# A change to a kernel

A Trainium2 kernel in raw Bass. Each change is traced through the code before it is run; then its result is given, and at the end why.

## The inputs

From the reference program:

~~~python
D_MODEL = 1024
BATCH = 1
SEQ = 1024
DEPTH = 1
DEC_BATCH = 8
DEC_SEQ = 4
PAST_LEN = 8192
PAGE_SIZE = 128
HEAD_DIM = 64
N_HEADS = 8
D_ATTN = N_HEADS * HEAD_DIM
D_CONV = D_MODEL - D_ATTN
CONV_WIDTH = 3
WINDOWS = (128, 512, 2048)
DILATIONS = (1, 4, 16)
MAX_WINDOW = max(WINDOWS)
Q_BLOCK = 128
D_IN = 3 * D_ATTN + 3 * D_CONV
D_FF = -(-8 * D_MODEL // (3 * 256)) * 256
RMS_EPS = 1e-6
ATTN_SCALE = HEAD_DIM ** -0.5
NEG_INF = -1e30
kernel_name = "hymba_longnet_shortconv_step"
_drawn_inputs = setup_inputs
def setup_inputs(seed: int = 0) -> dict:
    key = jax.random.key(seed)
    ks = jax.random.split(key, 16)
    f32 = jnp.float32
    n_buf = min(MAX_WINDOW, PAST_LEN)
    def nrm(k, shape, scale):
        return jax.random.normal(k, shape, f32) * scale
    return {
        'x_prompt': nrm(ks[0], (BATCH, SEQ, D_MODEL), 1.0),
        'x_sample': nrm(ks[1], (DEC_BATCH, DEC_SEQ, D_MODEL), 1.0),
        'state_attn_k': nrm(ks[2], (DEPTH, DEC_BATCH, n_buf, N_HEADS, HEAD_DIM), 1.0),
        'state_attn_v': nrm(ks[3], (DEPTH, DEC_BATCH, n_buf, N_HEADS, HEAD_DIM), 1.0),
        'state_conv': nrm(ks[4], (DEPTH, DEC_BATCH, CONV_WIDTH - 1, D_CONV), 1.0),
        'norm_mix_g': 1.0 + nrm(ks[5], (DEPTH, D_MODEL), 0.01),
        'w_in': nrm(ks[6], (DEPTH, D_MODEL, D_IN), D_MODEL ** -0.5),
        'w_conv': nrm(ks[7], (DEPTH, CONV_WIDTH, D_CONV), CONV_WIDTH ** -0.5),
        'w_out': nrm(ks[8], (DEPTH, D_ATTN + D_CONV, D_MODEL), (D_ATTN + D_CONV) ** -0.5),
        'norm_ffn_g': 1.0 + nrm(ks[9], (DEPTH, D_MODEL), 0.01),
        'w_gate': nrm(ks[10], (DEPTH, D_MODEL, D_FF), D_MODEL ** -0.5),
        'w_up': nrm(ks[11], (DEPTH, D_MODEL, D_FF), D_MODEL ** -0.5),
        'w_down': nrm(ks[12], (DEPTH, D_FF, D_MODEL), D_FF ** -0.5),
        'norm_final_g': 1.0 + nrm(ks[13], (D_MODEL,), 0.01),
    }
def setup_inputs(seed=0):
    import zlib
    import numpy as np
    out = dict(_drawn_inputs(seed))
    spreads = {}
    factors = {'norm_mix_g': 3.827,
     'norm_ffn_g': 39.864,
     'norm_final_g': 30.028,
     'state_attn_k': 2.942,
     'state_attn_v': 3.572}
    for name, (base, spread) in spreads.items():
        noise = np.random.default_rng([zlib.crc32(name.encode()), seed]).standard_normal(out[name].shape)
        drawn = base * np.exp(spread * noise) if base else spread * noise
        out[name] = __import__('jax').numpy.asarray(drawn.astype(out[name].dtype))
    for name, factor in factors.items():
        out[name] = (out[name] * factor).astype(out[name].dtype)
    return out
~~~

## The kernel

This version passes the check below. Parts that the changes do not touch are left out, as marked.

~~~python
from contextlib import ExitStack
import numpy as np
import concourse.bass as bass
from concourse import mybir
F32 = mybir.dt.float32
F32R = mybir.dt.float32r
I32 = mybir.dt.int32
I16 = mybir.dt.int16
ALU = mybir.AluOpType
ACT = mybir.ActivationFunctionType
AX = mybir.AxisListType
P = 128
D = 1024
KT = D // P
PROMPT = 1024
NB, NT = 8, 4
SAMP = NB * NT
TOK = PROMPT + SAMP
NC = 3
CH = TOK // NC
HEADS, HD = 8, 64
DA = HEADS * HD
PAST = 2048
FF = 2816
GROUPS = FF // (2 * P)
EPS = 1e-6
LN2, LN3 = float(np.log(2.0)), float(np.log(3.0))
MASKED = -1e30
SLOPE = [2.0 ** -(h + 1) for h in range(HEADS)]
QK_UNITS, V_UNITS, CONV_UNITS, OUT_UNITS, FFN_UNITS = 8, 4, 12, 8, 6 * GROUPS
UNITS = QK_UNITS + V_UNITS + CONV_UNITS + OUT_UNITS + FFN_UNITS
CONV0 = QK_UNITS + V_UNITS
OUT0 = CONV0 + CONV_UNITS
FFN0 = OUT0 + OUT_UNITS
RING = 3
STAGE = 2
PROWS = 4
QK_JOBS = QK_UNITS * NC
VT = PROMPT // P + 1
V_JOBS = 2 * VT
CONV_JOBS = CONV_UNITS * NC
IN_JOBS = QK_JOBS + V_JOBS + CONV_JOBS
def f32(ap):
    return ap.bitcast(F32)
def build(nc, xT, w, gains, taps, conv_state, state_k, state_v, yT, kT, v_out, conv_tail):
    with ExitStack() as ctx:
        def sb(name, shape, dt=F32):
            return ctx.enter_context(nc.sbuf_tensor(name, shape, dt))
        def sem(name):
            return ctx.enter_context(nc.semaphore(name))
        act_hi = sb("act_hi", [P, KT, TOK], F32R)
        act_lo = sb("act_lo", [P, KT, TOK], F32R)
        pair_hi = sb("pair_hi", [P, 4, TOK], F32R)
        pair_lo = sb("pair_lo", [P, 4, TOK], F32R)
        w_stage = sb("w_stage", [P, STAGE, 1024])
        w_hi = sb("w_hi", [P, RING, 1024], F32R)
# ... lines 57 to 96 left out
        last_hi, last_lo = (t[:, 0:4, :].rearrange("p k t -> p (k t)") for t in (pt_hi, pt_lo))
        silu = work[:, 2112:2112 + 2 * TOK].rearrange("p (f t) -> p f t", f=2)
        q_rows = work[0:SAMP, 3168:3168 + DA]
        h_c = acc_c = work[:, 0:TOK]
# ... lines 101 to 132 left out
        ps = ctx.enter_context(nc.psum_tensor("ps", [P, 8, 512], F32))
        qk_d = nc.dram_tensor("qk_d", [8, P, 2, TOK], F32).ap()
        v_d = nc.dram_tensor("v_d", [HEADS, P, KT, P], F32).ap()
        q_rows_d = nc.dram_tensor("q_rows_d", [SAMP, DA], F32).ap()
# ... lines 137 to 160 left out
        exped, pt_hi_done, low_done, mix_hi = sem("exped"), sem("pt_hi_done"), sem("low_done"), sem("mix_hi")
        h_sq, silu_done, hid_hi = sem("h_sq"), sem("silu_done"), sem("hid_hi")
        dve_chain = sem("dve_chain")
        mean_sq, y_done, lo_done = sem("mean_sq"), sem("y_done"), sem("lo_done")
# ... lines 165 to 171 left out
        h_done, h_ss = sem("h_done"), sem("h_ss")
        hidden, hid_lo, added = sem("hidden"), sem("hid_lo"), sem("added")
        block = ctx.enter_context(nc.Block())
        def norm_slot(which, i):
            return sq6[i % 6] if which == 0 else out32[:, 2 + i % 2, :]
        def cols(c):
            return slice(CH * c, CH * (c + 1))
        @block.sync
        def _(sp):
            def unit(u, slot=None):
                if slot is not None or u >= STAGE:
                    sp.wait_ge(w_split, 2 * (u - STAGE) + 2)
                s = u % STAGE if slot is None else slot
                sp.dma_start(w_stage[:, s, :], w[u]).then_inc(w_in[s], 16)
            unit(0)
# ... lines 187 to 193 left out
            def load_queries(n):
                b, which = divmod(n, 3)
                if which == 1:
                    sp.dma_start(qc, q_rows_d.rearrange("(b t) n -> b t n", b=NB)[b].unsqueeze(1)
                                 .broadcast_to([NT, 32, DA])).then_inc(ld_qc, 16)
                elif which == 2:
                    sp.dma_start(qn, q_rows_d.rearrange("(b t) n -> b (t n)", b=NB)[b].unsqueeze(0)
                                 .broadcast_to([P, NT * DA])).then_inc(ld_qn, 16)
            def load_keys(n):
                b, which = divmod(n, 3)
                if n >= 3:
                    sp.wait_ge(key_used, n + 1)
# ... lines 206 to 258 left out
            for p in range(4):
                for n in range(4):
                    if p < 3 and KEYS_EARLY + 4 * p + n + 3 < 3 * NB:
                        load_keys(KEYS_EARLY + 4 * p + n + 3)
                        load_queries(KEYS_EARLY + 4 * p + n + 3)
                    if n < 3 and 16 + 3 * p + n < OUT0 + 1 + STAGE:
                        unit(16 + 3 * p + n)
            sp.wait_ge(key_sum, 3 * NB)
# ... lines 267 to 276 left out
            def load_head(hh, tile):
                r = slice(HD * hh, HD * hh + HD)
                s = st_in[hh]
                for half in range(2):
                    d = slice(HD * half, HD * half + HD)
                    sp.dma_start(f32(st_q[hh][d]), qk_d[tile, r, half, 0:PROMPT]).then_inc(s, 16)
                    sp.dma_start(f32(st_khi[hh][d]), qk_d[4 + tile, r, 0, 0:PROMPT]).then_inc(s, 16)
                    sp.dma_start(f32(st_klo[hh][d]), qk_d[4 + tile, r, 1, 0:PROMPT]).then_inc(s, 16)
                sp.dma_start(f32(st_v[hh]), v_d[2 * tile + hh]).then_inc(s, 16)
# ... lines 286 to 303 left out
            for i in range(NC * KT):
                c, k = divmod(i, KT)
                sp.wait_ge(y_done, 2 * NC * KT + i + 1)
                sp.dma_start(yT[:, k, cols(c)], res[:, k, cols(c)]).then_inc(y_out, 16)
# ... lines 308 to 313 left out
        def _(pool):
# ... lines 315 to 317 left out
            chain(pool.affine_select(out=ident[:, :], in_=ident[:, :], compare_op=ALU.not_equal, fill=1.0,
                                     base=0, pattern=[[-1, P]], channel_multiplier=1))
            def split(u, slot, stage, arrived, released, hi=None, lo=None):
                pool.wait_ge(w_in[stage], arrived)
                if released is not None:
                    pool.wait_ge(job_done, released)
                    pool.tensor_tensor(gate_cell[:, 0:1], ones[:, 0:1], ones[:, 0:1], ALU.mult)
                hi, lo = (w_hi[:, slot, :], w_lo[:, slot, :]) if hi is None else (hi, lo)
                pool.tensor_copy(hi, w_stage[:, stage, :]).then_inc(w_split, 1)
                pool.wait_ge(w_split, 2 * u + 1)
                pool.tensor_tensor(lo, w_stage[:, stage, :], f32(hi), ALU.subtract).then_inc(w_split, 1)
            def straight(u):
                if u in (CONV0 - 1, UNITS - 1):
                    split(u, None, u % STAGE, 16 * (u // STAGE + 1), None, last_hi, last_lo)
                    return
                split(u, u % RING, u % STAGE, 16 * (u // STAGE + 1), jobs_through(u - RING) if u >= RING else None)
            straight(0)
            chain(pool.iota(age_i[:, :], pattern=[[-1, 1024]], base=896, channel_multiplier=1))
            for t in range(NT):
                q = slice(32 * t, 32 * t + 32)
                chain(pool.iota(age_cls_i[q, 0:3], pattern=[[-16, 3]], base=2048, channel_multiplier=-48))
                chain(pool.iota(age_cls_i[q, 3:6], pattern=[[-4, 3]], base=512, channel_multiplier=-12))
            chain(pool.iota(age_near_i[:, :], pattern=[[1, NT]], base=128, channel_multiplier=-1))
            chain(pool.iota(age_self_i[:, :, :], pattern=[[1, NT], [4, NB]], base=0, channel_multiplier=-1))
            chain(pool.affine_select(out=age_self_i[:, :, :], in_=age_self_i[:, :, :], compare_op=ALU.is_ge,
                                     fill=-1.0, base=0, pattern=[[0, NT], [-4, NB]], channel_multiplier=1))
            chain(pool.affine_select(out=age_self_i[:, :, :], in_=age_self_i[:, :, :], compare_op=ALU.is_ge,
                                     fill=-1.0, base=3, pattern=[[0, NT], [4, NB]], channel_multiplier=-1))
            chain(pool.memset(head_mask[:, :, :], 0.0))
            for t in range(NT):
                chain(pool.affine_select(out=head_mask[:, :, :], in_=head_mask[:, :, :],
                                         compare_op=ALU.not_equal, fill=1.0, base=-8 * t,
                                         pattern=[[-1, HEADS], [0, HD]], channel_multiplier=1))
            chain(pool.memset(sel_t[:, :], 1.0))
            chain(pool.affine_select(out=sel_t[:, :], in_=sel_t[:, :], compare_op=ALU.is_ge, fill=0.0,
                                     base=0, pattern=[[-8, NT]], channel_multiplier=1))
            pool.affine_select(out=sel_t[:, :], in_=sel_t[:, :], compare_op=ALU.is_ge, fill=0.0,
                               base=7, pattern=[[8, NT]], channel_multiplier=-1).then_inc(made, 1)
            straight(1)
            straight(2)
            for i in range(1, NC * KT, 2):
                c, k = divmod(i, KT)
                pool.wait_ge(hi_done, i + 1)
                pool.tensor_tensor(act_lo[:, k, cols(c)], norm_slot(0, i), f32(act_hi[:, k, cols(c)]),
                                   ALU.subtract).then_inc(pool_lo, 1)
            for u in range(3, OUT0 + 1):
                straight(u)
            def normalise(it, s):
                it, back, s = lagged(it, s)
                n = P * (s % KT + 1)
                if s % KT >= POOL_TILE:
                    pool.wait_ge(rec_done, 16 * it + s + 1 - 16 * back)
                    pool.tensor_tensor(prow[s % PROWS][:, 0:n], prow[s % PROWS][:, 0:n],
                                       row_rec[:, s % 4:s % 4 + 1].broadcast_to([P, n]),
                                       ALU.mult).then_inc(pool_normed, 1)
            def tick(it, s, first=False, last=False):
                if in_range(s - 1, first, last):
                    normalise(it, s - 1)
            for s in range(16):
                tick(0, s, first=True)
            with pool.Fori(1, 4) as it:
                for s in range(16):
                    tick(it, s)
            tick(4, 0, last=True)
            pool.wait_ge(pv_done, 4 * HEADS)
            for u in range(OUT0 + 1, FFN0 + 16):
                straight(u)
            with pool.Fori(0, 4) as it:
                for s in range(12):
                    u = FFN0 + 16 + s
                    split(12 * it + u, u % RING, u % STAGE, 96 * it + 16 * (u // STAGE + 1),
                          72 * it + jobs_through(u - RING))
            straight(UNITS - 2)
            straight(UNITS - 1)
            for j, (n, c) in enumerate(LAST_ORDER):
                pool.wait_ge(h_sq, NC * KT + j + 1)
                if n == 0:
                    pool.tensor_copy(ssum[:, cols(c)], sq6[j % 6]).then_inc(last_ss, 1)
                else:
                    pool.wait_ge(last_ss, j)
                    pool.tensor_tensor(ssum[:, cols(c)], ssum[:, cols(c)], sq6[j % 6], ALU.add).then_inc(last_ss, 1)
        @block.tensor
        def _(pe):
            def unit_ready(u):
                pe.wait_ge(w_split, 2 * u + 2)
            def three_pass(out, unit_slot, k, wcols, rhs_hi, rhs_lo, first, last):
                hi, lo = w_hi[:, unit_slot, wcols], w_lo[:, unit_slot, wcols]
                pe.matmul(out, hi, rhs_hi, start=first, stop=False)
                pe.matmul(out, hi, rhs_lo, start=False, stop=False)
                return pe.matmul(out, lo, rhs_hi, start=False, stop=last)
            def tile_job(bank, c, slot):
                for k in range(KT):
                    mm = three_pass(ps[:, bank, 0:CH], slot, k, slice(P * k, P * k + P),
                                    act_hi[:, k, cols(c)], act_lo[:, k, cols(c)], k == 0, k == KT - 1)
                mm.then_inc(job_done, 1)
            pe.wait_ge(made, 1)
            for k in range(KT):
                pe.wait_ge(sq_done, k + 1)
                for c in range(NC):
                    mm = pe.matmul(ps[:, c, 0:CH], ones[:, :], sq[k % 2][:, cols(c)], start=(k == 0), stop=(k == KT - 1))
                mm.then_inc(ss_done, 1)
            pe.wait_ge(mean_sq, NC)
            for j, (n, c) in enumerate(QK_ORDER):
                unit_ready(n)
                if n == 0:
                    pe.wait_ge(lo_done, KT // 2 * (c + 1))
                    pe.wait_ge(pool_lo, KT // 2 * (c + 1))
                if j >= 6:
                    pe.wait_ge(job_copied, j - 5)
                tile_job(j % 6, c, n % RING)
                if j == Q_ROWS_JOB:
                    pe.wait_ge(new_kept, 4)
                    for m in range(4):
                        mm = pe.transpose(ps[0:SAMP, 6, P * m:P * m + P], q_s[:, m, :], ident[:, :])
                    mm.then_inc(q_turned, 1)
            pe.wait_ge(new_kept, 8)
            for odd in range(2):
                if odd:
                    pe.wait_ge(self_scores, 1)
# ... lines 437 to 473 left out
            for p in range(4):
                for kind in range(3):
                    n = 3 * p + kind
                    unit_ready(CONV0 + n)
                    for c in range(NC):
                        j = QK_JOBS + V_JOBS + NC * n + c
                        pe.wait_ge(job_copied, j - (2 if n % 3 == 0 else 5))
                        tile_job(3 * (kind % 2) + c, c, n % RING)
                        if p == 3 and NC * kind + c in MAXIMA_BEHIND:
                            new_maxima(MAXIMA_BEHIND.index(NC * kind + c))
            pe.wait_ge(job_copied, IN_JOBS)
            def to_channels(b):
                pe.wait_ge(ob_done, b + 1)
                for n in range(4):
                    mm = pe.matmul(ps[:, 0, 32 * n + 4 * b:32 * n + 4 * b + 4], o_b[:, P * n:P * n + P],
                                   sel_t[:, :], start=True, stop=True)
                mm.then_inc(new_turned, 1)
# ... lines 491 to 514 left out
            def scores(it, s):
                it, back, s = lagged(it, s)
                hh, i = divmod(s, KT)
                if i == 0:
                    pe.wait_ge(st_in[hh], 112 * it + 112 * (1 - back))
                if not (is_first(it, back) and s < 2):
                    pe.wait_ge(biased, 16 * it + s - 1 - 16 * back)
                q = st_q[hh][:, P * i:P * i + P]
                for half, width in score_blocks(i):
                    kc = slice(512 * half, 512 * half + width)
                    out = ps[:, 2 * (s % 2) + half, 0:width]
                    pe.matmul(out, q, st_khi[hh][:, kc], start=True, stop=False)
                    mm = pe.matmul(out, q, st_klo[hh][:, kc], start=False, stop=True)
                mm.then_inc(scored, 1)
            def turn(it, s):
# ... lines 530 to 532 left out
                for f, (fs, bank, k0, nk) in enumerate(FILLS):
                    if fs != s:
                        continue
                    if not (is_first(it, back) and f < 3):
                        pe.wait_ge(pt_lo_done, 24 * it + f - 2 - 24 * back)
                    for k in range(nk):
# ... lines 539 to 541 left out
            def values(it, s):
                it, back, s = lagged(it, s)
                u = s // 2
                hh, i = divmod(s, KT)
                pe.wait_ge(pt_lo_done, 24 * it + fills_through(s) - 24 * back)
                if not (is_first(it, back) and u == 0):
                    pe.wait_ge(o_sum, 8 * it + u - 8 * back)
                for k in range(i + 1):
# ... lines 550 to 554 left out
            def tick(it, s, first=False, last=False):
                if (s - VALUES_LAG) % 2 == 1 and in_range(s - VALUES_LAG, first, last):
                    values(it, s - VALUES_LAG)
                if in_range(s - TURN_LAG, first, last):
                    turn(it, s - TURN_LAG)
                if not last:
                    scores(it, s)
# ... lines 562 to 572 left out
            def sum_of_squares(which, c):
                pe.wait_ge((h_ss, last_ss)[which], chunk_end(which, c))
                if which == 0 and c == 2:
                    pe.wait_ge(mean_sq, NC + 1)
                bank = 6 + c % 2 if which == 0 else c
                pe.matmul(ps[:, bank, 0:CH], ones[:, :], ssum[:, cols(c)], start=True, stop=True).then_inc(ss_all, 1)
            for j, (n, c) in enumerate(OUT_ORDER):
# ... lines 580 to 582 left out
                for k in range(KT):
                    hi, lo = (act_hi, act_lo) if k < 4 else (pair_hi, pair_lo)
                    mm = three_pass(ps[:, j % 6, 0:CH], (OUT0 + n) % RING, k, slice(P * k, P * k + P),
                                    hi[:, k % 4, cols(c)], lo[:, k % 4, cols(c)], k == 0, k == KT - 1)
# ... lines 587 to 589 left out
            def gate_up(it, g, first=False):
                if first:
                    for i, (n, c) in enumerate(FIRST_GATES):
                        if n == 0:
                            pe.wait_ge(lo_done, LOWS + KT * (c + 1))
                        unit_ready(FFN0 + n)
                        tile_job(3 * n + c, c, (FFN0 + n) % RING)
                        if i == 0:
                            sum_of_squares(0, 2)
                for n in range(2 if first else 0, 4):
                    u = FFN0 + n if first else FFN0 + 6 * g - 2 + n
                    unit_ready(12 * it + u)
                    for c in range(NC):
# ... lines 603 to 608 left out
            def down(it, g, last=False):
                u0 = UNITS - 2 if last else FFN0 + 6 * (g + 1) + 2
                unit_ready(u0 + 1 if last else 12 * it + u0 + 1)
                pe.wait_ge(hid_lo, 12 * it + 6 * g + 6)
                if last:
                    pe.wait_ge(added, NC * KT * (GROUPS - 1))
                else:
                    pe.wait_ge(hidden, 12 * it + 6 * (g + 1) + 1)
                for i in range(NC * KT):
                    n, c = LAST_ORDER[i] if last else divmod(i, NC)
                    if i >= 2:
                        if last:
# ... lines 621 to 623 left out
                    for f in range(2):
                        hi, lo = (last_hi, last_lo) if last and f else (w_hi[:, (u0 + f) % RING], w_lo[:, (u0 + f) % RING])
                        hi, lo = hi[:, P * n:P * n + P], lo[:, P * n:P * n + P]
                        out = ps[:, 6 + i % 2, 0:CH]
                        x_hi, x_lo = (t[:, 2 * (g % 2) + f, cols(c)] for t in (pair_hi, pair_lo))
                        pe.matmul(out, hi, x_hi, start=(f == 0), stop=False)
                        pe.matmul(out, hi, x_lo, start=False, stop=False)
                        mm = pe.matmul(out, lo, x_hi, start=False, stop=(f == 1))
                    mm.then_inc(job_done, 1)
                    if last and i in LAST_SUMS_BEHIND:
                        sum_of_squares(1, LAST_SUMS_BEHIND.index(i))
                if last:
# ... lines 636 to 643 left out
        def _(act):
            def copy(out, in_):
                return act.activation(out, in_, ACT.Copy)
            def take_root(which, c):
                act.wait_ge(mean_sq, NC * which + c + 1)
                act.activation(rstd[:, cols(c)], rstd[:, cols(c)], ACT.Sqrt).then_inc(root, 1)
            def normal_hi(which, c):
                for k in range(KT):
                    i = KT * c + k
                    act.wait_ge(y_done, NC * KT * which + i + 1)
                    copy(act_hi[:, k, cols(c)], norm_slot(which, i)).then_inc(hi_done, 1)
# ... lines 655 to 698 left out
            def exponentials(it, s):
                act.wait_ge(biased, 16 * it + s + 1)
                n = P * (s % KT + 1)
                act.activation(prow[s % PROWS][:, 0:n], prow[s % PROWS][:, 0:n], ACT.Exp, scale=-1.0,
                               bias=row_neg[:, s % 4:s % 4 + 1],
                               accum_out=row_sum[:, s % 4:s % 4 + 1]).then_inc(exped, 1)
            def high(it, s):
                it, back, s = lagged(it, s)
                u = s // 2
                for f, (fs, bank, k0, nk) in enumerate(FILLS):
                    if fs != s:
                        continue
                    act.wait_ge(turned, 24 * it + f + 1 - 24 * back)
                    if not (is_first(it, back) and u < 2):
                        act.wait_ge(pv_done, 8 * it + u - 1 - 8 * back)
                    copy(pts_hi[u % 2][:, k0:k0 + nk, P * (s % 2):P * (s % 2) + P],
                         ps[:, bank, 0:P * nk].rearrange("p (k t) -> p k t", k=nk)).then_inc(pt_hi_done, 1)
            def lower_half(it, s):
                it, back, s = lagged(it, s)
                u = s // 2
                act.wait_ge(pv_done, 8 * it + u + 1 - 8 * back)
                if not (is_first(it, back) and u < 2):
                    act.wait_ge(o_sum, 8 * it + u - 1 - 8 * back)
                copy(o_low[u % 2], ps[HD:P, 7, 0:256]).then_inc(low_done, 1)
            def outputs(it, s):
                it, back, s = lagged(it, s)
                u = s // 2
                r = slice(HD * (u // 4), HD * (u // 4) + HD)
                act.wait_ge(o_sum, 8 * it + u + 1 - 8 * back)
                copy(act_hi[r, it - back, 256 * (u % 4):256 * (u % 4) + 256], o32[u % 2][r]).then_inc(mix_hi, 1)
            def tick(it, s, first=False, last=False):
                if not last:
                    exponentials(it, s)
                if (s - HALF_LAG) % 2 == 1 and in_range(s - HALF_LAG, first, last):
                    lower_half(it, s - HALF_LAG)
                if in_range(s - HIGH_LAG, first, last):
                    high(it, s - HIGH_LAG)
                if (s - MIX_LAG) % 2 == 1 and in_range(s - MIX_LAG, first, last):
                    outputs(it, s - MIX_LAG)
# ... lines 738 to 744 left out
            def square(which, j):
                n, c = H_ORDERS[which][j]
                act.wait_ge(h_done, NC * KT * which + j + 1)
                if j >= 6:
                    act.wait_ge((h_ss, last_ss)[which], j - 5)
                act.activation(sq6[j % 6], res[:, n, cols(c)], ACT.Square).then_inc(h_sq, 1)
# ... lines 751 to 757 left out
            def gates(it, g, first=False):
                job = OUT_JOB0 + 24 if first else 72 * it + FFN_JOB0 + 36 * g
                for i in range(6):
                    f, c = FIRST_GATES[i] if first else divmod(i, NC)
                    act.wait_ge(job_done, job + i + 1)
                    if not first:
                        act.wait_ge(hid_lo, 12 * it + 6 * (g - 1) + i + 1)
                    act.activation(silu[:, f, cols(c)], ps[:, 3 * f + c, 0:CH], ACT.Silu).then_inc(silu_done, 1)
                for i in range(6):
                    f, c = divmod(i, NC)
                    act.wait_ge(hidden, 12 * it + 6 * g + i + 1)
                    if not first:
                        act.wait_ge(job_done, job)
                    copy(pair_hi[:, 2 * (g % 2) + f, cols(c)], silu[:, f, cols(c)]).then_inc(hid_hi, 1)
            gates(0, 0, first=True)
            with act.Fori(0, 5) as it:
# ... lines 774 to 781 left out
        def _(dve):
            chain = Chain(dve, dve_chain)
            def count_steps(out, age, age_i, n_i, a, b, scale):
                yield chain(dve.tensor_copy(age, age_i))
                yield chain(dve.tensor_scalar(n_i, age_i, 3, None, ALU.bitwise_and))
                yield chain(dve.tensor_scalar(b, n_i, 0.0, None, ALU.is_equal))
                yield chain(dve.scalar_tensor_tensor(a, age, 512.0, b, ALU.is_le, ALU.mult))
                yield chain(dve.scalar_tensor_tensor(a, age, 128.0, a, ALU.is_le, ALU.add))
                yield chain(dve.tensor_scalar(n_i, age_i, 15, None, ALU.bitwise_and))
                yield chain(dve.tensor_scalar(b, n_i, 0.0, None, ALU.is_equal))
                yield chain(dve.scalar_tensor_tensor(b, age, 2048.0, b, ALU.is_le, ALU.mult))
                yield chain(dve.tensor_tensor(a, a, b, ALU.add))
# ... lines 794 to 799 left out
            def count_log(*args):
                for _ in count_steps(*args):
                    pass
            def mean_square(which, c):
                if which == 0:
                    dve.wait_ge(ss_done, KT)
                else:
                    dve.wait_ge(ss_all, NC * (which - 1) + c + 1)
                bank = 6 + c % 2 if which == 1 else c
                dve.tensor_scalar(rstd[:, cols(c)], ps[:, bank, 0:CH], 1.0 / D, EPS, ALU.mult, ALU.add).then_inc(mean_sq, 1)
            def normal(which, c, k, dst):
                if k == 0:
                    dve.wait_ge(root, NC * which + c + 1)
                    chain(dve.reciprocal(rstd[:, cols(c)], rstd[:, cols(c)]))
                dve.scalar_tensor_tensor(dst, res[:, k, cols(c)], g_sb[:, which, k:k + 1], rstd[:, cols(c)],
                                         ALU.mult, ALU.mult).then_inc(y_done, 1)
            def norm(which, c):
                def low(i):
                    k = i % KT
                    if which == 0 and k % 2:
                        return
                    dve.wait_ge(hi_done, NC * KT * which + i + 1)
                    dve.tensor_tensor(act_lo[:, k, cols(c)], norm_slot(which, i), f32(act_hi[:, k, cols(c)]),
                                      ALU.subtract).then_inc(lo_done, 1)
                for k in range(KT):
                    i = KT * c + k
                    if which == 0 and i >= 6:
                        dve.wait_ge((lo_done, pool_lo)[k % 2], i // 2 - 2)
                    elif which and i >= 2:
                        dve.wait_ge(lo_done, LOWS + i - 1)
                    normal(which, c, k, norm_slot(which, i))
                    if k >= 1:
                        low(i - 1)
                low(KT * c + KT - 1)
            dve.wait_ge(consts_in, 48)
            for c in range(NC):
# ... lines 836 to 839 left out
            def low_part(j, hi, lo, src, wait):
                dve.wait_ge(part_hi, wait)
                dve.tensor_tensor(lo, src, f32(hi), ALU.subtract).then_inc(part_lo, 1)
            def keys(n):
                b, which = divmod(n, 3)
                if which < 2:
                    k_blk, ld = ((k_far, ld_far), (k_mid, ld_mid))[which]
# ... lines 847 to 866 left out
            for j in range(QK_JOBS + V_JOBS):
                dve.wait_ge(job_copied, j + 1)
                src, hl = out32[:, j % 2, :], out_hl[:, j % 2, :]
                if j < QK_JOBS:
                    n, c = QK_ORDER[j]
                    if c == NC - 1:
                        keep, scale = (q_s, HD ** -0.5) if n < 4 else (k_s, 1.0)
                        dve.tensor_scalar(keep[:, n % 4, :], src[:, CH - SAMP:CH], scale, None,
                                          ALU.mult).then_inc(new_kept, 1)
                    hi, lo = hl[:, 0:CH], hl[:, CH:2 * CH]
                else:
                    vb, tt = divmod(j - QK_JOBS, VT)
                    src = src[:, 0:256].rearrange("p (h d) -> p h d", h=4)
                    parts = hl[:, 0:512].rearrange("p (h s d) -> p h s d", h=4, s=2)
                    hi, lo = parts[:, :, 0, :], parts[:, :, 1, :]
                if j >= QK_JOBS and tt == VT - 1:
                    dve.tensor_copy(v_s[:, 256 * vb:256 * vb + 256],
                                    out32[0:SAMP, j % 2, 0:256]).then_inc(part_lo, 1)
# ... lines 885 to 899 left out
            def new_tokens_shift():
# ... lines 901 to 907 left out
                for s, age, cnt, n in ((s_cls, age_cls, cnt_cls, P), (s_near, age_near, cnt_near, P),
                                       (s_self, age_self, cnt_self, SAMP)):
                    a3 = age[:, :].unsqueeze(2) if s is not s_self else age[:, :].rearrange("p (t b) -> p t b", t=NT)
                    c3 = cnt[:, :].unsqueeze(2) if s is not s_self else cnt[:, :].rearrange("p (t b) -> p t b", t=NT)
                    for h in range(HEADS):
                        view = s[:, :, :, h]
# ... lines 914 to 930 left out
                own = s_self[:, :, :, :].rearrange("p t b h -> p (t b h)")
                chain(dve.tensor_tensor(near, near, ps[:, 6, 0:256], ALU.subtract))
                chain(dve.tensor_tensor(own, own, ps[0:SAMP, 6, 0:256], ALU.subtract))
                for t in range(NT):
                    q = slice(32 * t, 32 * t + 32)
                    v = s_cls[q, :, :, :].rearrange("p j b h -> p j (b h)")
                    ins = dve.tensor_tensor(v, v, ps[q, 6, 64 * t:64 * t + 64].unsqueeze(1).broadcast_to([32, 6, 64]),
                                            ALU.subtract)
                    if t < NT - 1:
                        chain(ins)
                ins.then_inc(shifted, 1)
            for p in range(4):
# ... lines 943 to 953 left out
                for k in range(3):
                    w_k = taps_sb[:, p, k:k + 1]
                    for acc, u in ((acc_c[:, 0:PROMPT], u_c[:, k:k + PROMPT]), (acc_s, u_s[:, :, k:k + NT])):
                        if k == 0:
                            chain(dve.tensor_scalar(acc, u, w_k, None, ALU.mult))
                        else:
                            chain(dve.scalar_tensor_tensor(acc, u, w_k, acc, ALU.mult, ALU.add))
# ... lines 961 to 966 left out
                chain(dve.tensor_tensor(y_c, acc_c, b_c, ALU.mult))
                chain(dve.tensor_copy(pair_hi[:, p, :], y_c))
                dve.tensor_tensor(pair_lo[:, p, :], y_c, f32(pair_hi[:, p, :]), ALU.subtract).then_inc(conv_free, 1)
            dve.wait_ge(conv_free, 5)
            dve.wait_ge(new_exp, 10)
# ... lines 972 to 981 left out
            for b in range(NB):
# ... lines 983 to 988 left out
                for _ in range(2):
                    next(tables, None)
            dve.wait_ge(new_turned, NB)
            dve.tensor_copy(o_s, ps[:, 0, 0:P]).then_inc(new_mixed, 1)
# ... lines 993 to 995 left out
            dve.tensor_tensor(act_lo[:, 0:4, PROMPT:TOK], o4, f32(act_hi[:, 0:4, PROMPT:TOK]),
                              ALU.subtract).then_inc(new_mixed, 1)
            dve.wait_ge(new_mixed, 2)
            def head_bias(hh):
                chain(dve.scalar_tensor_tensor(bias_h[hh], age_f, neg8slope[:, 0:1], count8, ALU.mult, ALU.add))
                chain(dve.tensor_scalar(neg8slope[:, :], neg8slope[:, :], 0.5, None, ALU.mult))
            def reciprocals(it, s):
                it, back, s = lagged(it, s)
                dve.wait_ge(exped, 16 * it + s + 1 - 16 * back)
                dve.reciprocal(row_rec[:, s % 4:s % 4 + 1], row_sum[:, s % 4:s % 4 + 1]).then_inc(rec_done, 1)
            def biased_scores(it, s):
                hh, i = divmod(s, KT)
                n = P * (i + 1)
                dve.tensor_tensor_reduce(
                    prow[s % PROWS][:, 0:n],
                    ps[:, 2 * (s % 2):2 * (s % 2) + 2, :].rearrange("p a b -> p (a b)")[:, 0:n],
                    bias_h[hh][:, 896 - P * i:1024], -HD ** -0.5, 3e38, ALU.add, ALU.min,
                    row_neg[:, s % 4:s % 4 + 1]).then_inc(biased, 1)
            def normalise(it, s):
                it, back, s = lagged(it, s)
                n = P * (s % KT + 1)
                if s % KT >= POOL_TILE:
                    return
                dve.wait_ge(rec_done, 16 * it + s + 1 - 16 * back)
                dve.tensor_scalar(prow[s % PROWS][:, 0:n], prow[s % PROWS][:, 0:n], row_rec[:, s % 4:s % 4 + 1], None,
                                  ALU.mult).then_inc(normed, 1)
            def low_probs(it, s):
                it, back, s = lagged(it, s)
                u = s // 2
                for f, (fs, bank, k0, nk) in enumerate(FILLS):
                    if fs != s:
                        continue
                    dve.wait_ge(pt_hi_done, 24 * it + f + 1 - 24 * back)
                    qs = slice(P * (s % 2), P * (s % 2) + P)
                    dve.tensor_tensor(pts_lo[u % 2][:, k0:k0 + nk, qs],
                                      ps[:, bank, 0:P * nk].rearrange("p (k t) -> p k t", k=nk),
                                      f32(pts_hi[u % 2][:, k0:k0 + nk, qs]), ALU.subtract).then_inc(pt_lo_done, 1)
            def outputs(it, s):
                it, back, s = lagged(it, s)
                u = s // 2
                r = slice(HD * (u // 4), HD * (u // 4) + HD)
                if not (is_first(it, back) and u < 2):
                    dve.wait_ge(mix_lo, 8 * it + u - 1 - 8 * back)
                dve.wait_ge(low_done, 8 * it + u + 1 - 8 * back)
                dve.tensor_tensor(o32[u % 2][r], ps[0:HD, 7, 0:256], o_low[u % 2], ALU.add).then_inc(o_sum, 1)
            def mixed(it, s):
                it, back, s = lagged(it, s)
                u = s // 2
                r = slice(HD * (u // 4), HD * (u // 4) + HD)
                qs = slice(256 * (u % 4), 256 * (u % 4) + 256)
                dve.wait_ge(mix_hi, 8 * it + u + 1 - 8 * back)
                dve.tensor_tensor(act_lo[r, it - back, qs], o32[u % 2][r], f32(act_hi[r, it - back, qs]),
                                  ALU.subtract).then_inc(mix_lo, 1)
            def tick(it, s, first=False, last=False):
                if not last:
                    if s % KT == BIAS_TICK:
                        head_bias((s // KT + 1) % 2)
                    dve.wait_ge(scored, 16 * it + s + 1)
                    if not (first and s < PROWS):
                        back = 1 if s < PROWS else 0
                        dve.wait_ge(turned, 24 * it + fills_through((s - PROWS) % 16) - 24 * back)
                if in_range(s - 1, first, last):
                    reciprocals(it, s - 1)
                if not last:
                    biased_scores(it, s)
                if (s - SUM_LAG) % 2 == 1 and in_range(s - SUM_LAG, first, last):
                    outputs(it, s - SUM_LAG)
                if in_range(s - 1, first, last):
                    normalise(it, s - 1)
                if in_range(s - LOW_LAG, first, last):
                    low_probs(it, s - LOW_LAG)
                if (s - MIX_LOW_LAG) % 2 == 1 and in_range(s - MIX_LOW_LAG, first, last):
                    mixed(it, s - MIX_LOW_LAG)
            head_bias(0)
            for s in range(16):
                tick(0, s, first=True)
            with dve.Fori(1, 4) as it:
                start = chain.loop(it - 1, HEAD_CHAIN, 3)
                for s in range(16):
                    tick(it, s)
                chain.end(start)
            for s in range(LAST_TICKS):
                tick(4, s, last=True)
            def add_product(which, j):
                n, c = H_ORDERS[which][j]
                dve.wait_ge(job_done, (OUT_JOB0, LAST_JOB0)[which] + j + 1)
                if which == 0:
                    dve.wait_ge(x2_in[n], 16)
                bank = j % 6 if which == 0 else 6 + j % 2
                dve.tensor_tensor(res[:, n, cols(c)], ps[:, bank, 0:CH], res[:, n, cols(c)],
                                  ALU.add).then_inc(h_done, 1)
            def add_squares(j):
                n, c = OUT_ORDER[j]
                dve.wait_ge(h_sq, j + 1)
                if n == 0:
                    dve.tensor_copy(ssum[:, cols(c)], sq6[j % 6]).then_inc(h_ss, 1)
                else:
                    dve.wait_ge(h_ss, OUT_ORDER.index((n - 1, c)) + 1)
                    dve.tensor_tensor(ssum[:, cols(c)], ssum[:, cols(c)], sq6[j % 6], ALU.add).then_inc(h_ss, 1)
            for j in range(NC * KT):
                add_product(0, j)
                if j >= 1:
                    add_squares(j - 1)
                if j in SUMS_BEHIND:
                    mean_square(1, SUMS_BEHIND.index(j))
                    norm(1, SUMS_BEHIND.index(j))
            add_squares(NC * KT - 1)
            mean_square(1, 2)
            norm(1, 2)
            def hidden_of(it, g, first=False):
                job = OUT_JOB0 + 24 + 6 if first else 72 * it + FFN_JOB0 + 36 * g + 6
                def low(i):
                    f, c = divmod(i, NC)
                    dve.wait_ge(hid_hi, 12 * it + 6 * g + i + 1)
                    dve.tensor_tensor(pair_lo[:, 2 * (g % 2) + f, cols(c)], silu[:, f, cols(c)],
                                      f32(pair_hi[:, 2 * (g % 2) + f, cols(c)]), ALU.subtract).then_inc(hid_lo, 1)
                for i in range(6):
                    f, c = divmod(i, NC)
                    dve.wait_ge(job_done, job + i + 1)
                    dve.wait_ge(silu_done, 12 * it + 6 * g + (FIRST_GATES.index((f, c)) if first else i) + 1)
                    dve.tensor_tensor(silu[:, f, cols(c)], ps[:, 3 * f + c, 0:CH], silu[:, f, cols(c)],
                                      ALU.mult).then_inc(hidden, 1)
                    if i >= 1:
                        low(i - 1)
                low(5)
            hidden_of(0, 0, first=True)
            with dve.Fori(0, 5) as it:
                for g in (1, 2):
                    hidden_of(it, g)
                    for i in range(NC * KT):
                        n, c = divmod(i, NC)
                        dve.wait_ge(job_done, 72 * it + FFN_JOB0 + 36 * g + 12 + i + 1)
                        dve.tensor_tensor(res[:, n, cols(c)], ps[:, 6 + i % 2, 0:CH], res[:, n, cols(c)],
                                          ALU.add).then_inc(added, 1)
            tiles = []
            for j in range(NC * KT):
                add_product(1, j)
                if tiles:
                    normal(2, *tiles.pop(0))
                if j - 1 in LAST_SUMS_BEHIND:
                    c = LAST_SUMS_BEHIND.index(j - 1)
                    mean_square(2, c)
                    tiles += [(c, k, res[:, k, cols(c)]) for k in range(KT)]
            for tile in tiles:
                normal(2, *tile)
            mean_square(2, 2)
            for k in range(KT):
                normal(2, 2, k, res[:, k, cols(2)])
class Chain:
    def __init__(self, eng, sem):
        self.eng, self.sem, self.base, self.n = eng, sem, 0, 0
    def __call__(self, ins):
        ins.then_inc(self.sem, 1)
        self.n += 1
        self.eng.wait_ge(self.sem, self.base + self.n)
    def loop(self, it, per, turns):
        self.base, self.per, self.turns = it * per, per, turns
        return self.n
    def end(self, start):
        assert self.n - start == self.per, (self.n - start, self.per)
        self.base, self.n = 0, start + self.per * self.turns
QK_ORDER = [(n, c) for c in range(NC) for n in (0, 1)] + [(n, c) for n in range(2, QK_UNITS) for c in range(NC)]
OUT_ORDER = [(n, c) for n in range(OUT_UNITS - 3) for c in range(NC)] + [
    (n, c) for c in range(NC) for n in range(OUT_UNITS - 3, OUT_UNITS)]
LAST_ORDER = [(n, c) for c in range(NC) for n in range(KT)]
FIRST_GATES = [(f, c) for c in range(NC) for f in range(2)]
H_ORDERS = [OUT_ORDER, LAST_ORDER]
Q_ROWS_JOB = 13
KEYS_EARLY = 12
FIRST_KEYS_BEHIND = [7, 8, 9]
KEYS_BEHIND = [18 + 2 * n for n in range(KEYS_EARLY)]
MAXIMA_BEHIND = [4, 5, 6]
HEAD_CHAIN = 2 * 2
TURN_LAG, VALUES_LAG = 3, 5
HIGH_LAG, HALF_LAG, MIX_LAG = 1, 3, 4
LOW_LAG, SUM_LAG, MIX_LOW_LAG = 2, 4, 6
LAST_TICKS = MIX_LOW_LAG + 1
BIAS_TICK = 1
POOL_TILE = 2
OUT_JOB0 = IN_JOBS
FFN_JOB0 = OUT_JOB0 + 24 + 12 - 36
LAST_JOB0 = OUT_JOB0 + 24 + 12 + 36 * (GROUPS - 1)
LOWS = NC * KT // 2
SUMS_BEHIND = [18, 22]
LAST_SUMS_BEHIND = [11, 19]
def chunk_end(which, c):
    return max(j for j, (n, cc) in enumerate(H_ORDERS[which]) if cc == c) + 1
def jobs_through(u):
    if u < QK_UNITS:
        return QK_ORDER.index((u, NC - 1)) + 1
    if u < CONV0:
        return QK_JOBS + VT * ((u - QK_UNITS) // 2 + 1)
    if u < OUT0:
        return QK_JOBS + V_JOBS + NC * (u - CONV0 + 1)
    if u < FFN0:
        return IN_JOBS + OUT_ORDER.index((u - OUT0, NC - 1)) + 1
    if u < FFN0 + 2:
        return IN_JOBS + len(OUT_ORDER) + FIRST_GATES.index((u - FFN0, NC - 1)) + 1
    if u < FFN0 + 4:
        return IN_JOBS + NC * (u - OUT0 + 1)
    g, s = divmod(u - FFN0 - 4, 6)
    base = OUT_JOB0 + 24 + 12 + 36 * g
    return base + (NC * (s + 1) if s < 4 else 36)
def parts_before(j):
    return sum(1 for i in range(j % 2, j, 2) if not (i >= QK_JOBS and (i - QK_JOBS) % VT == VT - 1))
def rows_before(j):
    return sum(1 for i in range(j % 2, j, 2) if i >= QK_JOBS // 2)
PARTS_STORED = [parts_before(QK_JOBS + V_JOBS), parts_before(QK_JOBS + V_JOBS + 1)]
ROWS_STORED = [rows_before(QK_JOBS + V_JOBS), rows_before(QK_JOBS + V_JOBS + 1)]
def fills():
    out = []
    for s in range(2 * KT):
        i = s % KT
        if i < 4:
            out.append((s, 0, i + 1))
        else:
            out += [(s, 0, 4), (s, 4, i - 3)]
    return [(s, 4 + f % 3, k0, n) for f, (s, k0, n) in enumerate(out)]
FILLS = fills()
def lagged(it, s):
    return it, (1 if s < 0 else 0), s % 16
def is_first(it, back):
    return isinstance(it, int) and it - back == 0
def in_range(s, first, last):
    return s >= 0 if first else s < 0 if last else True
def norstd_through(s):
    return sum(1 for i in range(s + 1) if (i % KT >= POOL_TILE) == (s % KT >= POOL_TILE))
def fills_through(s):
    return sum(1 for f in FILLS if f[0] <= s)
def score_blocks(i):
    n = P * (i + 1)
    return [(0, max(256, n))] if n <= 512 else [(0, 512), (1, max(256, n - 512))]
def weight_units(w_in, w_out, w_gate, w_up, w_down):
    def tile(w, c):
        return w[:, c:c + P].reshape(KT, P, P).transpose(1, 0, 2).reshape(P, 1024)
    def wide(w, c, half):
        return w[512 * half:512 * half + 512, c:c + 256].reshape(4, P, 256).transpose(1, 0, 2).reshape(P, 1024)
    def gates(g):
        return [tile(w_gate, 256 * g), tile(w_gate, 256 * g + P), tile(w_up, 256 * g), tile(w_up, 256 * g + P)]
    def downs(g):
        return [w_down[256 * g + P * f:256 * g + P * f + P, :] for f in range(2)]
    units = [tile(w_in, P * n) for n in range(8)]
    units += [wide(w_in, 2 * DA + 256 * vb, half) for vb in range(2) for half in range(2)]
    for p in range(4):
        units += [tile(w_in, 3 * DA + off + P * p) for off in (0, 2 * (D - DA), D - DA)]
    units += [tile(w_out, P * n) for n in range(KT)]
    units += gates(0)
    for g in range(1, GROUPS):
        units += gates(g) + downs(g - 1)
    units += downs(GROUPS - 1)
    return np.ascontiguousarray(np.stack(units))
def kernel(x_prompt, x_sample, state_attn_k, state_attn_v, state_conv, norm_mix_g, w_in, w_conv, w_out,
# ... lines 1248 to 1265 left out
    args = [nc.dram_tensor(f"in_{n}", v.shape, F32, kind="ExternalInput").ap() for n, v in arrays.items()]
    args += [nc.dram_tensor(f"out_{n}", s, F32, kind="ExternalOutput").ap() for n, s in outs.items()]
# ... lines 1268 to 1273 left out
    tail = tail.transpose(2, 1, 0).reshape(18, D - DA)
    return (a(y[:PROMPT])[None], a(y[PROMPT:]).reshape(NB, NT, D),
            a(k[:PROMPT])[None, None], a(v[:PROMPT])[None, None], a(tail[:2])[None, None],
            a(k[PROMPT:]).reshape(1, NB, NT, HEADS, HD), a(v[PROMPT:]).reshape(1, NB, NT, HEADS, HD),
            a(tail[2:]).reshape(1, NB, 2, D - DA))
~~~

## The check

Each version is built for the chip and then run in the instruction-level simulator with its race detector on. The run must end, and the outputs must be finite and agree with the reference within bounds. A version can fail by a data race, a semaphore race, a deadlock, NaN or inf, wrong values, a read of memory that it has not written, or a refusal by the build. The simulator fills memory that was never written with NaN and refuses most reads of bytes that still belong to an earlier tile.

## Change 1, to the kernel above

~~~diff
--- before.py
+++ after.py
@@ -379,15 +379,27 @@
                 for s in range(16):
                     tick(it, s)
             tick(4, 0, last=True)
+            def hidden_low(it, u):
+                g, half = lows_behind(u)
+                if g is None:
+                    return
+                for i in range(NC * half, NC * half + NC):
+                    f, c = divmod(i, NC)
+                    pool.wait_ge(hid_hi, 12 * it + 6 * g + i + 1)
+                    pool.tensor_tensor(pair_lo[:, 2 * (g % 2) + f, cols(c)], silu[:, f, cols(c)],
+                                       f32(pair_hi[:, 2 * (g % 2) + f, cols(c)]), ALU.subtract).then_inc(hid_lo, 1)
             pool.wait_ge(pv_done, 4 * HEADS)
             for u in range(OUT0 + 1, FFN0 + 16):
                 straight(u)
+                hidden_low(0, u)
             with pool.Fori(0, 4) as it:
                 for s in range(12):
                     u = FFN0 + 16 + s
                     split(12 * it + u, u % RING, u % STAGE, 96 * it + 16 * (u // STAGE + 1),
                           72 * it + jobs_through(u - RING))
+                    hidden_low(it, u)
             straight(UNITS - 2)
+            hidden_low(0, UNITS - 2)
             straight(UNITS - 1)
             for j, (n, c) in enumerate(LAST_ORDER):
                 pool.wait_ge(h_sq, NC * KT + j + 1)
@@ -1104,20 +1116,12 @@
             norm(1, 2)
             def hidden_of(it, g, first=False):
                 job = OUT_JOB0 + 24 + 6 if first else 72 * it + FFN_JOB0 + 36 * g + 6
-                def low(i):
-                    f, c = divmod(i, NC)
-                    dve.wait_ge(hid_hi, 12 * it + 6 * g + i + 1)
-                    dve.tensor_tensor(pair_lo[:, 2 * (g % 2) + f, cols(c)], silu[:, f, cols(c)],
-                                      f32(pair_hi[:, 2 * (g % 2) + f, cols(c)]), ALU.subtract).then_inc(hid_lo, 1)
                 for i in range(6):
                     f, c = divmod(i, NC)
                     dve.wait_ge(job_done, job + i + 1)
                     dve.wait_ge(silu_done, 12 * it + 6 * g + (FIRST_GATES.index((f, c)) if first else i) + 1)
                     dve.tensor_tensor(silu[:, f, cols(c)], ps[:, 3 * f + c, 0:CH], silu[:, f, cols(c)],
                                       ALU.mult).then_inc(hidden, 1)
-                    if i >= 1:
-                        low(i - 1)
-                low(5)
             hidden_of(0, 0, first=True)
             with dve.Fori(0, 5) as it:
                 for g in (1, 2):
@@ -1196,6 +1200,11 @@
     g, s = divmod(u - FFN0 - 4, 6)
     base = OUT_JOB0 + 24 + 12 + 36 * g
     return base + (NC * (s + 1) if s < 4 else 36)
+def lows_behind(u):
+    if u < FFN0 + 5:
+        return None, None
+    g, s = divmod(u - FFN0 - 5, 6)
+    return (g, s) if s < 2 else (None, None)
 def parts_before(j):
     return sum(1 for i in range(j % 2, j, 2) if not (i >= QK_JOBS and (i - QK_JOBS) % VT == VT - 1))
 def rows_before(j):
~~~

### Trace

1. The diff, hunk by hunk.
 - Pool: new `hidden_low(it, u)`. It reads `silu` and `pair_hi`, writes `pair_lo[:, 2*(g%2)+f, cols(c)]`, waits on `hid_hi` and increments `hid_lo`.
 - Pool: calls to it after each `straight(u)` for u in 25..FFN0+15, after each `split` in the `Fori(0, 4)`, and once after `straight(UNITS - 2)`.
 - Vector: `low(i)` and its calls leave `hidden_of`, together with the vector engine's `hid_hi` waits.
 - Module level: new `lows_behind(u)`, which maps a unit to a group and a half.

2. Constants. GROUPS = 2816/256 = 11, so FFN_UNITS = 66. QK, V, CONV and OUT give 8+4+12+8 = 32, so FFN0 = 32, OUT0 = 24, UNITS = 98. By `weight_units`, gates(0) are units 32..35. For g from 1 to 10, gates(g) start at 36+6(g-1) and downs(g-1) follow. Thus gates(10) are 90..93, downs(9) are 94 and 95, downs(10) are 96 and 97.

3. Operands of the new instruction. `pool.tensor_tensor` takes two SBUF inputs and an SBUF output, `work` columns and `pair_*` tiles. The Trainium skill's PSUM page bars GpSimd from PSUM; no operand here is there. The shape is the one that the vector engine used, [P, 344]. `f32(pair_hi...)` is a bitcast and `pair_lo` is F32R as before. Legal.

4. Who writes what the new instruction reads? `silu[:, f, cols(c)]` is multiplied in place by the vector engine, `.then_inc(hidden, 1)`. Scalar waits `act.wait_ge(hidden, 12 * it + 6 * g + i + 1)` and copies into `pair_hi`, `.then_inc(hid_hi, 1)`. Pool waits `hid_hi` at `12 * it + 6 * g + i + 1`. For g=0, i=0 that is 1; for i=5 it is 6. Both reads are ordered after their writers through that chain.

5. Is `silu` overwritten while Pool still reads it? Scalar's next-group Silu has `act.wait_ge(hid_lo, 12 * it + 6 * (g - 1) + i + 1)`: for g=1, i=0 it needs 1, which now comes from the Pool instruction that read that block. The vector engine's next in-place multiply waits `silu_done`, which follows that Silu. Removing the vector engine's own `hid_hi` waits leaves no gap there, since that chain still passes through `hid_lo`.

6. Is `pair_lo` overwritten while the tensor engine still reads it? Group 2 reuses slot 0, read by the down product of group 0. Scalar's copy into `pair_hi` for g≥1 waits `act.wait_ge(job_done, job)` with job = FFN_JOB0+36g. For g=2 that is OUT_JOB0+72, the end of group 0's 24 down jobs after 36+12. Pool's write follows `hid_hi`, hence that count. For g=0 the previous readers are the output-projection jobs; `hidden` needs `job_done` above OUT_JOB0+30, and the Trainium skill states that matmuls complete in program order. Closed.

7. Does Pool block itself at the first trip? lows_behind(37) = divmod(0, 6) = (0, 0) and lows_behind(38) = (0, 1). Before the first lows, splits 36 and 37 are done. The lows need `hid_hi` 1..3, from `hidden` 1..3, from group 0's up jobs on units 34 and 35. Those units are split already. Split 38 needs jobs_through(35) = IN_JOBS+36, also group 0 only. The printed start of `down` for group 0 waits `hid_lo` ≥ 6, met after unit 38, and `hidden` ≥ 7, from gates(1), units 36..39. Split 39 needs jobs_through(36) = OUT_JOB0+39, the first tile of gates(1), which does not depend on `hid_lo` 4..6 in any printed line. No cycle is seen.

8. Second trip. Unit 43 waits jobs_through(40) = OUT_JOB0+72, all down jobs of group 0. Those need the vector engine's adds, which follow hidden_of for group 1; its `silu_done` 7..12 needs `hid_lo` 1..6, all present. Then lows for group 1, `hid_hi` 7..12, come behind units 43 and 44. `gates(1)` copies need only `job_done` OUT_JOB0+36. The chain moves.

9. The `Fori`. u = 48+s: u-37 = 11..22. s=1 gives 12 → (2, 0), s=2 → (2, 1), s=7 gives 18 → (3, 0), s=8 → (3, 1). With 12*it added, it=0 covers groups 2 and 3, it=1 groups 4 and 5, it=2 groups 6 and 7, it=3 groups 8 and 9. The waits are 12*3+18+1 = 55 up to 60 for group 9. With groups 0 and 1 before the loop, `hid_lo` stands at 60.

10. Which call handles group 10? It needs lows_behind = (10, 0) and (10, 1), that is u = 37+60 = 97 and u = 98. The only call left is `hidden_low(0, UNITS - 2)`, u = 96. 96-37 = 59, divmod(59, 6) = (9, 5), and s = 5 is not below 2, so lows_behind returns (None, None). The function returns with no instruction. Nothing is called for 97, and 98 does not exist. Does any other engine still increment `hid_lo`? The removed `low` was the vector engine's only source, and the printed lines hold no other. Lines are left out of the scalar and tensor sections, but `hid_lo` is the lows' count there, waited on rather than raised in what is printed. The total is 60.

11. Who needs more than 60? Scalar's gates for group 10 need at most 60: 12*4+6*1+6. That Silu, the vector engine's `hidden` 61..66 and the `hid_hi` 61..66 copies can finish. The tensor engine's last down has `pe.wait_ge(hid_lo, 12 * it + 6 * g + 6)`. The call is left out, but its group is 10 in whichever split of it and g is used: 6*10+6 = 66. With 60 reached, that wait never passes.

12. Consequences. Without the last down, `add_product(1, 0)` waits on `job_done` LAST_JOB0+1 for ever. Scalar's `square` waits on `h_done`, and Pool, past `straight(UNITS - 1)`, sits at `pool.wait_ge(h_sq, NC * KT + 1)`. SP waits on `y_done`. No later Pool instruction would raise `hid_lo`.

13. Weighing. Accesses before that point are ordered by `hid_hi`, `hid_lo` and `job_done`, so no earlier race is forecast. The missing six lows of group 10 are certain on every schedule and stop the run at 60 against 66. Forecast: deadlock in the last down product.

Verdict before the run: it deadlocks (chance of passing: 3 in 100).

### Result

The version deadlocked.

~~~text
DeadlockException: Deadlock detected!
simulate(): machine quiescent with 24 timeline(s) still parked — deadlock:
  core 0 I-1402: parked on SemWait { wait: SyncWait { sync_type: semaphore, id: 161, ant_name: Some("h_sq"), wait_mode: sem_ge_imm, wait_value: Some(25), wait_reg: None }, receive_overhead_ns: 35 }
  core 0 I-632: parked on SemWait { wait: SyncWait { sync_type: semaphore, id: 166, ant_name: Some("y_done"), wait_mode: sem_ge_imm, wait_value: Some(49), wait_reg: None }, receive_overhead_ns: 0 }
  core 0 I-6413: parked on SemWait { wait: SyncWait { sync_type: semaphore, id: 188, ant_name: Some("hid_lo"), wait_mode: sem_ge_imm, wait_value: Some(66), wait_reg: None }, receive_overhead_ns: 12 }
  core 0 I-7642: parked on SemWait { wait: SyncWait { sync_type: semaphore, id: 185, ant_name: Some("h_done"), wait_mode: sem_ge_imm, wait_value: Some(25), wait_reg: None }, receive_overhead_ns: 8 }
  core 0 I-9636: parked on SemWait { wait: SyncWait { sync_type: semaphore, id: 142, ant_name: Some("job_done"), wait_mode: sem_ge_imm, wait_value: Some(475), wait_reg: None }, receive_overhead_ns: 7 }
[cut]
~~~

## Trying a fix

Steps 10 and 11 found this. The tensor engine is parked on `hid_lo` 66, with 60 reached: `hidden_low(0, UNITS - 2)` selects no group. Vector's `job_done` 475, scalar's `h_done` 25, Pool's `h_sq` 25 and SP's `y_done` 49 follow from it; the message is cut.

~~~diff
--- before.py
+++ after.py
@@ -400,6 +400,7 @@
                     hidden_low(it, u)
             straight(UNITS - 2)
-            hidden_low(0, UNITS - 2)
             straight(UNITS - 1)
+            hidden_low(0, UNITS - 1)
+            hidden_low(0, UNITS)
             for j, (n, c) in enumerate(LAST_ORDER):
                 pool.wait_ge(h_sq, NC * KT + j + 1)
~~~

`lows_behind(97)` and `lows_behind(98)` give (10, 0) and (10, 1), so six lows wait on `hid_hi` 61 to 66 and bring `hid_lo` to 66. Splits 96 and 97 come first and need only group 10's gate and up jobs, not its lows, so no cycle is seen. Pool reaches the `h_sq` waits afterwards. The remaining risk is a race at the tail in left-out lines or aliased `work` columns; the `hid_lo` chain should cover it. Chance of passing: 90 in 100.

The patched version passed the check.

The pass confirms that the calls for units 97 and 98 let the last `down` finish, with no race or wrong value reported at the tail; the patched version was not run on a chip. The patch cures the fault: `hid_lo` now rises by 66. All lows stay on Pool. Group 10's lows come after the split of unit 97, and the call that is removed emitted no instruction. No other printed place needs mending.

## Why change 1 failed

The deciding rule, from the code, is that a wait needs increments that add up to at least its value. In the passing kernel `low`, inside `hidden_of`, ran six times for each of the 11 groups, so the count could not fall short. A chip would hang too: the Trainium skill's page on hangs lists unsatisfiable semaphore waits as a cause (not run).

The trace in hindsight. The forecast was right. Step 10 decided it, with step 11's 60 against 66; the message confirms the 66 that step 11 drew from a call in left-out lines. Three side claims are false. Step 3 gives the shape as "[P, 344]": CH is 1056/3 = 352, so each block is [P, 352]. Step 7: "`hidden` 1..3, from group 0's up jobs on units 34 and 35": these wait for `job_done` OUT_JOB0+31 to 33, unit 34 alone. Step 8: "copies need only `job_done` OUT_JOB0+36": they also wait for `hidden` 7 to 12. None of them bears on the fault. Steps 7 and 8 rested partly on left-out lines of `gate_up` and `down`; the failing run reached the last `down`, so no earlier cycle stopped it, and the patched version ran to its end.

To carry over. When counted work moves to another engine's unrolled schedule with a lag, list which call serves the last group and add up the increments against the final consumer's wait, since a lag can push the last trips past the end of the schedule.
